# A change to a kernel

A Trainium2 kernel in raw Bass. Each change is traced through the code before it is run; then its result is given, and at the end why.

## The inputs

From the reference program:

~~~python
D_MODEL = 1024
BATCH = 1
SEQ = 1024
DEPTH = 1
DEC_BATCH = 1
DEC_SEQ = 256
PAST_LEN = 128
GRID_W = 64
BLOCK = 128
WINDOW = 128
ROPE_THETA = 10000.0
EPS = 1e-6
NEG_INF = -1e30
A_HEADS = 16
A_KV = 4
A_HD = 64
A_Q = A_HEADS * A_HD
A_KVW = A_KV * A_HD
B_HEADS = 8
B_KV = 2
B_HD = 128
B_Q = B_HEADS * B_HD
B_KVW = B_KV * B_HD
IN_COLS = A_Q + 2 * A_KVW + B_Q + 2 * B_KVW
IN_SPLITS = (A_Q, A_Q + A_KVW, A_Q + 2 * A_KVW, A_Q + 2 * A_KVW + B_Q, A_Q + 2 * A_KVW + B_Q + B_KVW)
N_BRANCH = 2
PK_HEADS = 8
N_KEYS = 128
N_EXPERTS = N_KEYS * N_KEYS
PK_DIM = 256
PK_HALF = PK_DIM // 2
PK_TOPK = 16
PEER_CHUNK = 128
kernel_name = 'hybrid_window_axial_peer_encoder'
_drawn_inputs = setup_inputs
def setup_inputs(seed: int = 0) -> dict:
    key = jax.random.key(seed)
    ks = jax.random.split(key, 20)
    f32 = jnp.float32
    D = D_MODEL
    def nrm(k, shape, scale):
        return jax.random.normal(k, shape, f32) * scale
    return {
        'x_prompt': nrm(ks[0], (BATCH, SEQ, D), 1.0),
        'x_sample': nrm(ks[1], (DEC_BATCH, DEC_SEQ, D), 1.0),
        'g_mix': 1.0 + nrm(ks[2], (DEPTH, D), 0.02),
        'w_in': nrm(ks[3], (DEPTH, D, IN_COLS), D ** -0.5),
        'w_gate': nrm(ks[4], (DEPTH, D, N_BRANCH * D), D ** -0.5),
        'b_gate': nrm(ks[5], (DEPTH, N_BRANCH * D), 0.02),
        'sink': nrm(ks[6], (DEPTH, A_HEADS), 0.5),
        'q_norm_g': 1.0 + nrm(ks[7], (DEPTH, B_HD), 0.02),
        'k_norm_g': 1.0 + nrm(ks[8], (DEPTH, B_HD), 0.02),
        'w_oa': nrm(ks[9], (DEPTH, A_Q, D), A_Q ** -0.5),
        'w_ob': nrm(ks[10], (DEPTH, B_Q, D), B_Q ** -0.5),
        'w_out': nrm(ks[11], (DEPTH, D, D), D ** -0.5),
        'g_ffn': 1.0 + nrm(ks[12], (DEPTH, D), 0.02),
        'w_query': nrm(ks[13], (DEPTH, D, PK_HEADS * PK_DIM), D ** -0.5),
        'sub_keys': nrm(ks[14], (DEPTH, PK_HEADS, 2, N_KEYS, PK_HALF), PK_HALF ** -0.5),
        'expert_u': nrm(ks[15], (DEPTH, N_EXPERTS, D), D ** -0.5),
        'expert_v': nrm(ks[16], (DEPTH, N_EXPERTS, D), PK_HEADS ** -0.5),
        'g_final': 1.0 + nrm(ks[17], (D,), 0.02),
    }
def setup_inputs(seed=0):
    import zlib
    import numpy as np
    out = dict(_drawn_inputs(seed))
    spreads = {}
    factors = {'g_mix': 4.646,
     'b_gate': 8.0,
     'sink': 8.0,
     'q_norm_g': 8.0,
     'k_norm_g': 8.0,
     'g_final': 8.251,
     'g_ffn': 8.0}
    for name, (base, spread) in spreads.items():
        noise = np.random.default_rng([zlib.crc32(name.encode()), seed]).standard_normal(out[name].shape)
        drawn = base * np.exp(spread * noise) if base else spread * noise
        out[name] = __import__('jax').numpy.asarray(drawn.astype(out[name].dtype))
    for name, factor in factors.items():
        out[name] = (out[name] * factor).astype(out[name].dtype)
    return out
~~~

## The kernel

This version passes the check below. Parts that the changes do not touch are left out, as marked.

~~~python
import concourse.bass as bass
from concourse import mybir
from contextlib import ExitStack
F32 = mybir.dt.float32
F32R = mybir.dt.float32r
BF16 = mybir.dt.bfloat16
I32 = mybir.dt.int32
U32 = mybir.dt.uint32
ALU = mybir.AluOpType
ACT = mybir.ActivationFunctionType
AXX = mybir.AxisListType.X
P = 128
D = 1024
KD = D // P
# ... lines 15 to 29 left out
HEADS, KEYS, TOPK = 8, 128, 16
SLOTS = HEADS * TOPK
Q = 32
class Chain:
    def __init__(self, eng, sem):
        self.eng, self.sem = eng, sem
# ... lines 36 to 43 left out
    def leave(self, trips):
        assert self.n == self.per, (self.n, self.per)
# ... lines 46 to 59 left out
    def sem(self, name):
        handle = self.nc.alloc_semaphore(name=f"{self.tag}_{name}")
        self.sems.append(handle)
        return handle
# ... lines 64 to 69 left out
CHUNKS = COLS // CW
ORDER = (2, 3, 4, 5, 0, 1, 6, 7, 8, 9)
CHUNKS_AHEAD = 3
class Hidden:
    def __init__(self, nc, m, kept, tile, experts, g_final, x2, out, ring):
# ... lines 75 to 85 left out
        self.dotted, self.gelued, self.weighted, self.added = (m.sem(n) for n in ("dotted", "gelued", "weighted", "added"))
# ... lines 87 to 100 left out
    def gather_upto(self, pool, slots):
        while self.gathered < slots:
# ... lines 103 to 122 left out
    def add_of(self, dve, s, group):
        nc = self.nc
        if s % group == 0:
            c = slice(s, s + group)
            dve.wait_ge(self.gelued, s + group)
# ... lines 128 to 149 left out
    def gelu(self, act, s, group):
        c = slice(s, s + group)
        act.wait_ge(self.dotted, s + group)
        self.nc.scalar.activation(self.ge[:, c], self.dot[:, c], ACT.Gelu).then_inc(self.gelued, group)
# ... lines 154 to 158 left out
class Plan:
# ... lines 160 to 175 left out
    def added_by(self, place):
        done = list(self.order())[:(place + 1) * self.total // self.places]
        return self.first + sum(stage == "add" for stage, s in done)
# ... lines 179 to 184 left out
    def act(self, bg, act, place):
        for s in self.gelus(place):
            bg.gelu(act, s, self.group)
    def pool(self, bg, pool, place):
        bg.gather_upto(pool, min(SLOTS, self.added_by(place) + bg.RING))
def phase_norm(nc, sems, tag, nt, x, g_mix, ident_d, ident, eps, const_ld, eps_set, hT, load_weights):
    with ExitStack() as ctx:
# ... lines 192 to 201 left out
        with nc.Block() as block:
# ... lines 203 to 252 left out
            def _(pe):
                pe.wait_ge(const_ld, 32)
                for t in range(nt):
# ... lines 256 to 258 left out
                    for k in range(KD):
                        last = nc.tensor.transpose(tp[:, t % 2, k * P:(k + 1) * P], ht[:, t % 2, k * P:(k + 1) * P], ident[:])
                    last.then_inc(h_transposed, 1)
def phase_project(nc, sems, tag, nt, x, g_mix, w_all, ident_d, proj, rope, k_norm_g, state_d, given=None, bg=None):
    with ExitStack() as ctx:
        m = Mem(nc, ctx, sems, tag)
        NL, RB, SIDES = (CHUNKS_AHEAD, 1, 1) if bg else (6, 2, 2)
        hT, w = given or (m.sb("hT", [P, KD, nt * P]), m.sb("w", [P, NL, KD, CW]))
# ... lines 267 to 300 left out
        UNITS = CHUNKS * nt
        plan = Plan(0, SLOTS, UNITS, 1, 1)
        STEP = 5 if nt > 4 else 3
        KEY_LAG = 5 if nt > 4 else 3
        def key_tile(u, stage_of_key):
            t, off = divmod(u - (4 * nt + 1) - stage_of_key, STEP)
            return t if off == 0 and 0 <= t < nt else None
        with nc.Block() as block:
            @block.sync
            def _(sp):
# ... lines 311 to 318 left out
                for u in range(UNITS):
                    c, t = divmod(u, nt)
# ... lines 321 to 343 left out
                if bg:
                    sp.wait_ge(mm_tile, nt * (CHUNKS - 1))
                    bg.load_last(sp, w[:, (CHUNKS - 2) % NL, :, :].rearrange("p (a k) c -> p a (k c)", k=KD // 4))
                    bg.store(sp)
                for s in range(SG):
                    sp.wait_ge(stored[s], 16 * len(range(s, UNITS, SG)))
# ... lines 350 to 359 left out
            def _(act):
                for u in range(UNITS):
                    c, t = divmod(u, nt)
# ... lines 363 to 388 left out
            def _(dve):
# ... lines 390 to 393 left out
                for u in range(UNITS):
                    c, t = divmod(u, nt)
# ... lines 396 to 434 left out
            def _(pe):
                for u in range(UNITS):
                    c, t = divmod(u, nt)
# ... lines 438 to 442 left out
                    for k in range(KD):
                        last = nc.tensor.matmul(acc[:, u % 4, :], hT[:, k, t * P:(t + 1) * P], w[:, c % NL, k, :],
                                                start=(k == 0), stop=(k == KD - 1))
# ... lines 446 to 473 left out
class Early:
    def __init__(self, nc, m, w):
        self.w0, self.ld, self.src = m.sb("w0", [P, KD, 512]), m.sem("ld"), w
    def load(self, sp):
        sp.dma_start(self.w0[:], self.src.rearrange("(k p) c -> p k c", p=P)[:, :, 0:512]).then_inc(self.ld, 16)
class Fills:
    def __init__(self, G, banks, hiding):
        self.number, self.engine, self.count = {}, [], []
        done = [0, 0]
        def add(name, side):
            self.number[name] = len(self.engine)
            done[side] += 1
            self.engine.append(side)
            self.count.append(done[side])
# ... lines 488 to 499 left out
        self.total = done
# ... lines 501 to 513 left out
    def done(self, *name):
        return self.count[self.number[name]]
def phase_attend(nc, tag, nt, proj, rope, masks, sink, q_norm_g, ident_d, state_d, mixed, bg=None, slots=0, early=None):
    sems = []
    with ExitStack() as ctx:
# ... lines 519 to 559 left out
        def target(name):
            kind, i = name[0], name[1]
            if kind == "q":
                return qT[:, i % 2, 4 * name[2]:4 * name[2] + 4, :]
            if kind == "a":
                return pT_a[:, name[2] % 2, :]
            if kind == "b":
                return pT_b[:, 512 * name[3]:512 * name[3] + min(512, KEYS_B - 512 * name[3])]
            return OT[:, 512 * name[2]:512 * name[2] + 512]
        def empty(eng, copy, mine, name):
            if fills.side(*name) != mine:
                return
            kind, i = name[0], name[1]
            eng.wait_ge(t_full, fills.at(*name) + 1)
            if kind == "q" and i >= 2:
                eng.wait_ge(sa_full, BH * (i - 1))
                eng.wait_ge(sb_full, BH * (i - 1))
            if kind == "a" and BH * i + name[2] // 2:
                eng.wait_ge(values_a, BH * i + name[2] // 2)
            if kind == "b" and BH * i + name[2]:
                eng.wait_ge(values_b, BH * i + name[2])
            if kind == "o" and i:
                eng.wait_ge(ot_stored, 16 * i)
            copy(target(name), source(name)).then_inc(t_free[mine], 1)
        with nc.Block() as block:
            @block.sync
            def _(sp):
# ... lines 587 to 608 left out
                for i in range(G):
# ... lines 610 to 616 left out
                    for name in (("o", i, 1), ("o", i, 3)):
                        sp.wait_ge(t_free[fills.side(*name)], fills.done(*name))
# ... lines 619 to 656 left out
            def _(act):
# ... lines 658 to 673 left out
                for i in range(G):
                    for g in range(BH):
# ... lines 676 to 688 left out
                        if bg and g in (1, 5):
                            bg.gelu(act, hidden(i, g - 1), 4)
# ... lines 691 to 773 left out
            def _(pe):
# ... lines 775 to 778 left out
                def moved(*name):
                    pe.wait_ge(t_free[fills.side(*name)], fills.done(*name))
# ... lines 781 to 848 left out
                for i in range(G):
                    for g in range(BH):
# ... lines 851 to 859 left out
                        for kind, j, c in fills.others(i, g, G):
                            (queries if kind == "q" else results)(j, c)
# ... lines 862 to 864 left out
def phase_merge(nc, tag, G, x, mixed, proj, b_gate, w_oa, w_ob, w_out, ident_d, x2, bg=None, first=0, early=None):
    sems = []
    with ExitStack() as ctx:
# ... lines 868 to 870 left out
        wa = (early.w0, m.sb("wa1", [P, KD, 512]))
        wb = tuple(m.sb(f"wb{h}", [P, KD, 512]) for h in range(2))
        wo = m.sb("wo", [P, KD, D])
# ... lines 874 to 897 left out
        with nc.Block() as block:
# ... lines 899 to 1013 left out
            def _(pe):
                def branch(i, h):
                    if h == 0:
                        pe.wait_ge(mix_ld[i % 2], 16 * (i // 2 + 1))
                    for br, w in enumerate((wa, wb)):
# ... lines 1019 to 1022 left out
                        for k in range(KD):
                            last = nc.tensor.matmul(Y[:, br, h * 512:h * 512 + 512],
                                                    mixT[:, i % 2, (br * KD + k) * P:(br * KD + k + 1) * P],
                                                    w[h][:, k, :], start=(k == 0), stop=(k == KD - 1))
                        last.then_inc(y_full, 1)
                def transpose(i):
# ... lines 1029 to 1033 left out
                    for k in range(KD):
                        last = nc.tensor.transpose(tb[:, k * P:(k + 1) * P], merged[:, k * P:(k + 1) * P], ident[:])
                    last.then_inc(m_transposed, 1)
                def project(i):
# ... lines 1038 to 1042 left out
                    for h in range(2):
                        for k in range(KD):
                            last = nc.tensor.matmul(Z[:, h * 512:h * 512 + 512], mT[:, k * P:(k + 1) * P],
                                                    wo[:, k, h * 512:h * 512 + 512], start=(k == 0), stop=(k == KD - 1))
# ... lines 1047 to 1049 left out
def phase_query(nc, tag, x2, g_ffn, w_query, sub_keys, ident_d, iota_d, kept, x_next, g_mix, first_ds, hT_next, w_first):
    sems = []
    with ExitStack() as ctx:
        m = Mem(nc, ctx, sems, tag)
        B = ST
        assert B == 2 and PT_ == HEADS
        ident, iota, gffn, gmix = m.sb("ident", [P, P]), m.sb("iota", [P, TOPK]), m.sb("gffn", [P, D]), m.sb("gmix", [P, D])
        wq, keys = m.sb("wq", [P, 2, KD, 512]), m.sb("keys", [P, 2 * HEADS, KEYS])
        eps = m.sb("eps", [P, 1])
        xn, h_, hT = m.sb("xn", [P, B, D]), m.sb("h", [P, B, D]), m.sb("hT", [P, KD, B * P])
# ... lines 1060 to 1064 left out
        rest = m.sb("rest", [P, B, 2, KEYS])
# ... lines 1066 to 1071 left out
        qp, sc = m.ps("qp", [P, 2, 2, B, P]), m.ps("sc", [P, 2, B, 2, KEYS])
# ... lines 1073 to 1083 left out
        with nc.Block() as block:
# ... lines 1085 to 1172 left out
            def _(dve):
                link = Chain(dve, chain)
                each = range(B)
                def top16(lists):
                    def top8(eight, scores):
                        for vals, index, *rows in lists:
                            last = nc.vector.max(vals[:, eight], rows[scores])
                        link(last)
                        for vals, index, *rows in lists:
                            last = nc.vector.max_index(index[:, eight], vals[:, eight], rows[scores])
                        return last
                    top8(slice(0, 8), 0)
                    for vals, index, scores, left in lists:
# ... lines 1186 to 1190 left out
                def choose(h):
# ... lines 1192 to 1215 left out
                    link(nc.vector.scalar_tensor_tensor(idx[:, :, h * TOPK:(h + 1) * TOPK], sel[:, :, 0, :], float(KEYS),
# ... lines 1217 to 1242 left out
            def _(pe):
                def query(h):
# ... lines 1245 to 1248 left out
                    for p in range(2):
                        c = (2 * (h % 2) + p) * P
                        for k in range(KD):
                            last = nc.tensor.matmul(qp[:, h % 2, p, :, :].rearrange("p b c -> p (b c)"), wq[:, h // 2 % 2, k, c:c + P],
                                                    hT[:, k, :], start=(k == 0), stop=(k == KD - 1))
# ... lines 1254 to 1262 left out
                def transpose_t(t):
# ... lines 1264 to 1266 left out
                    for k in range(KD):
# ... lines 1268 to 1270 left out
                for i in range(B):
                    pe.wait_ge(h_ready, i + 1)
                    for k in range(KD):
# ... lines 1274 to 1286 left out
GATHERED, DENSE = (0, 1, 2, 3, 4), (5, 6, 7)
NORM_ORDER = (0, 5, 6, 7, 1, 2, 3, 4)
TURNED = len(DENSE) * P
JB = 4
EXPERT_CHUNKS = KEYS // JB
PAIR = 2
STEPS = SLOTS // PAIR
BLOCK = 4
LEAD = 5
# ... lines 1296 to 1301 stand in the diff
    def advance(self, k, whole=True):
        for _ in range(k):
            if self.e == len(GATHERED) * (STEPS + 1):
                return
            n, g = divmod(self.e, STEPS + 1)
            self.e += 1
            self.on("step", n, g)
            if g == STEPS:
                self.on("close", n)
                continue
            octet, off = 8 * n + g // 8, g % 8
            heads = {5: (8, 9), 6: (10, 11), 7: (12,)}.get(octet, (octet + LEAD,) if octet > 7 else ())
            for turn, head in enumerate(heads):
                if head >= HEADS * len(GATHERED):
                    continue
                tile, h = divmod(head, HEADS)
                four = slice(h - 3, h + 1)
                if whole and off == 1 + 2 * turn:
                    self.pick(tile, h)
                if not whole and off in (1, 3):
                    self.on("choose", tile, h, off // 2)
                if h % 4 == 3 and off == 5:
                    self.on("decode", tile, four)
                if h % 4 == 3 and off == 6:
                    self.on("soften", tile, four)
                if h % 4 == 3 and off == 7:
                    self.on("gates", tile, four)
    def pick(self, tile, h):
        for part in range(2):
            self.on("choose", tile, h, part)
    def pick_dense(self, tile, h):
        self.pick(tile, h)
        if h % 4 == 3:
            self.on("decode", tile, slice(h - 3, h + 1))
    def walk(self):
        on, first, every = self.on, DENSE[0], slice(0, HEADS)
        ends = {0: 0, 1: 1, 3: 2, 5: 4, 7: 6}
        for v in range(38):
            if v < 32:
                on("query", v)
            if 1 <= v <= 32:
                on("spread_q", v - 1)
            if v == 1:
                on("late")
            if v % 2 == 0 and 2 <= v <= 32:
                on("scores", (v - 2) // 2)
            if v % 2 and 3 <= v <= 33:
                on("spread_s", (v - 3) // 2)
            h, at = divmod(v - 5, 4)
            if 0 <= h < HEADS and at == 0:
                self.pick(GATHERED[0], h)
                if h in ends:
                    on("decode", GATHERED[0], slice(ends[h], h + 1))
                    on("soften", GATHERED[0], slice(ends[h], h + 1))
            if 0 <= h < HEADS and at == 1 and h in ends:
                on("gates", GATHERED[0], slice(ends[h], h + 1))
# ... lines 1358 to 1361 left out
            if v >= 12:
                self.advance(1 + v % 2)
        done = 0
        def blocks(k):
            nonlocal done
            for _ in range(k):
                on("block", done)
                if done:
                    on("spread_b", done - 1)
                done += 1
        def turned(d):
            on("soften", first + d, every)
            self.advance(1)
# ... lines 1375 to 1399 stand in the diff
                on("gelu", last[1])
            elif last:
# ... lines 1402 to 1410 stand in the diff
                spent += cost[kind]
                self.advance(before + round(rest * min(1.0, spent / whole)) - self.e, False)
            if c == 0 or c == EXPERT_CHUNKS:
                settle()
                last = None
            if c < EXPERT_CHUNKS:
                on("mult", c)
# ... lines 1418 to 1424 stand in the diff
        BACK = RING // PAIR
        NQ = P // Q
        NG, ND = len(GATHERED), len(DENSE)
        ident, iota = m.sb("ident", [P, P]), m.sb("iota", [P, P])
        gfin, keys, eps = m.sb("gfin", [P, D]), m.sb("keys", [P, 2 * HEADS, KEYS]), m.sb("eps", [P, 1])
        ring, h2, xr = m.sb("ring", [P, RING, 2 * D]), m.sb("h2", [P, 2, D]), m.sb("xr", [P, D])
        junk = m.sb("junk", [P, 2, D], mybir.dt.bfloat16)
        ysq, yo = m.sb("ysq", [P, 2, D]), m.sb("yo", [P, D])
        hT0, area = m.sb("hT0", [P, KD, 512]), m.sb("area", [P, 16384])
        top, topi = m.sb("top", [P, 2, TOPK]), m.sb("topi", [P, 3, 2, 4, TOPK], U32)
        topb, table = m.sb("topb", [P, 2, 4, TOPK], BF16), m.sb("table", [P, 2, TOPK], BF16)
        rest = m.sb("rest", [P, 2, KEYS])
# ... lines 1437 to 1443 left out
        diag = m.sb("diag", [P, 2, PAIR, Q])
        scl = m.sb("scl", [P, SCL, 2 * KEYS])
        ij_sb, gd_sb, ijgT = m.sb("ij", [P, 2, SLOTS]), m.sb("gd", [P, SLOTS]), m.sb("ijgT", [P, 2, 3, P])
        fold, unfold = m.sb("fold", [P, Q]), m.sb("unfold", [P, 2, Q])
        stat, fin, last3 = m.sb("stat", [P, 3, NT]), m.sb("fin", [P, 3]), m.sb("last3", [P, 3, ND])
        wq = area[:, 0:8192].rearrange("p (b k c) -> p b k c", b=2, k=KD)
        hT1 = area[:, 8192:12288].rearrange("p (k c) -> p k c", k=KD)
# ... lines 1451 to 1455 left out
        built = area[:, 0:8192].rearrange("p (b c j t) -> p b c j t", b=2, c=EXPERT_CHUNKS, j=JB)
# ... lines 1457 to 1459 left out
        oacc = area[:, 0:3072].rearrange("p (t c) -> p t c", t=ND)
        gc = area[:, 3072:6144].rearrange("p (b k j t) -> p b k j t", b=2, k=TURNED // Q, j=JB)
        vt = area[:, 6144:10240].rearrange("p (h j c) -> p h j c", h=2, j=JB)
        ut = area[:, 10240:13312].rearrange("p (b k c) -> p b k c", b=3, k=KD)
        act_e = area[:, 13312:16384].rearrange("p (b j t) -> p b j t", b=2, j=JB)
# ... lines 1465 to 1468 left out
        dx = area[:, 10240:13312].rearrange("p (t c) -> p t c", t=ND)
        dsq = area[:, 13312:16384].rearrange("p (t c) -> p t c", t=ND)
        dy = area[:, 6144:9216].rearrange("p (t c) -> p t c", t=ND)
        acc, wk = m.ps("acc", [P, NQ, 512]), m.ps("wk", [P, 4, 512])
# ... lines 1473 to 1479 left out
        s_stored, built_stored = ([m.sem(f"{n}{b}") for b in range(2)] for n in ("s_stored", "built_stored"))
        scl_free, best_ready, exp_ready = (m.sem(n) for n in ("scl_free", "best_ready", "exp_ready"))
        heads_chosen = [m.sem(f"heads_chosen{n}") for n in range(NG)]
        ij_ready, ij_turned, ij_spread = (m.sem(n) for n in ("ij_ready", "ij_turned", "ij_spread"))
        a_ready, b_ready, gp_full, gp_spread = (m.sem(n) for n in ("a_ready", "b_ready", "gp_full", "gp_spread"))
        h_ld, row_ld = [m.sem(f"h_ld{b}") for b in range(2)], [m.sem(f"row_ld{r}") for r in range(RING)]
        gates_ready, dotted, gelued, weighted, diag_ready, used = (m.sem(n) for n in ("gates_ready", "dotted", "gelued", "weighted", "diag_ready", "used"))
# ... lines 1487 to 1492 stand in the diff
        def place(tile):
            return 1 if tile in DENSE else tile % 2 * 2
        order = []
        Turns(lambda what, *a: order.append(a[:2]) if what == "choose" and a[2] == 0 else None).walk()
        gate_order = []
        Turns(lambda what, *a: gate_order.extend([a] if what == "gates" and a[0] in GATHERED else [])).walk()
        def gates_upto(tile, h):
# ... lines 1500 to 1504 left out
        def vector_b(i):
            return i >= BLOCKS and i % 2 == 1
        def scalar_bs(count):
            return sum(not vector_b(i) for i in range(count))
        def kind_of(tile):
            return 0 if tile in GATHERED else 1 + (tile - DENSE[0]) % 2
# ... lines 1511 to 1523 left out
        with nc.Block() as block:
            @block.sync
            def _(sp):
                picked = 0
                def load_scores(i):
# ... lines 1529 to 1531 left out
                    at = NORM_ORDER.index(tile)
# ... lines 1533 to 1536 left out
                    sp.dma_start(scl[:, i % SCL, :], scores_d[h, at]).then_inc(scl_ld[i % SCL], 16)
# ... lines 1538 to 1544 left out
                def choose(tile, h, part):
                    nonlocal picked
# ... lines 1547 to 1549 left out
                def load_h(n):
# ... lines 1551 to 1554 left out
                    sp.dma_start(h2[:, n % 2, :], h_d[n - 1]).then_inc(h_ld[n % 2], 16)
# ... lines 1556 to 1561 left out
                        sp.dma_start(xr[:], x2[rows(n), :]).then_inc(xr_ld, 16)
                    if g == 6 and n:
                        store(n - 1)
                def store(n):
                    sp.wait_ge(yo_ready, n + 1)
                    sp.dma_start(out[rows(n), :], yo[:]).then_inc(out_stored, 16)
                def load_u(j):
                    if j < 3:
# ... lines 1570 to 1576 stand in the diff
                    sp.dma_start(vt[:, half, :, :], src[:, c * JB:(c + 1) * JB, at:at + 512]).then_inc(v_ld[half], 16)
# ... lines 1578 to 1587 stand in the diff
                    load_v(0, 1)
                def stage1(j):
                    if j + 3 < KEYS:
                        load_u(j + 3)
                def stage2(c, g):
# ... lines 1593 to 1598 stand in the diff
                        load_gates(c + 2)
                def finish():
                    sp.wait_ge(s1_full, KEYS)
                    sp.dma_start(dx, x2[DENSE[0] * P:, :].rearrange("(t p) c -> p t c", p=P)).then_inc(dx_ld, 16)
                    for t in range(ND):
                        sp.wait_ge(dx_ready, t + 1)
                        sp.dma_start(out[rows(DENSE[t]), :], dy[:, t, :]).then_inc(dx_stored, 16)
                def load_x(k):
# ... lines 1607 to 1620 left out
                for k in range(4, 8):
                    sp.wait_ge(h_ready, k + 1)
                    sp.dma_start(h_d[k - 4], hs_[:, k, :]).then_inc(h_stored, 16)
                walk(spread_s=spread_s, choose=choose, step=step, built=all_built, stage1=stage1, stage2=stage2,
# ... lines 1625 to 1627 left out
                sp.wait_ge(dx_stored, 16 * ND)
# ... lines 1629 to 1643 left out
            def _(act):
# ... lines 1645 to 1657 left out
                def spread_q(v):
                    b, p = divmod(v, 2)
# ... lines 1660 to 1662 left out
                    nc.scalar.copy(qT[:, b % 2, p, :], wk[:, v % 2, :]).then_inc(q_ready, 1)
                    if v % 8 == 7 and v // 8 + 2 < 4:
                        load_wq(act, v // 8 + 2)
                def spread_s(b):
                    h, grp = divmod(b, 2)
                    for x in range(2):
# ... lines 1669 to 1671 left out
                        nc.scalar.copy(scs[:, x, :], wk[:, 2 + x, :]).then_inc(s_ready, 1)
                        act.wait_ge(s_ready, 2 * b + x + 1)
                        at = 4 * grp + 2 * x
                        act.dma_start(scores_d[h, at:at + 2].rearrange("y p f -> p y f"),
                                      scs[:, x, :].rearrange("p (y f) -> p y f", y=2)).then_inc(s_stored[x], 16)
                def soften(tile, hs):
                    nonlocal softened
# ... lines 1679 to 1682 left out
                def turn(d):
                    act.wait_ge(ij_turned, d + 1)
                    if d >= 2:
                        act.wait_ge(gp_full, BLOCKS * (d - 1))
                        act.wait_ge(a_ready, BLOCKS * (d - 1))
                    nc.scalar.copy(ijgT[:, d % 2, :, :].rearrange("p a c -> p (a c)"), wk[:, 0, 0:3 * P]).then_inc(ij_spread, 1)
                def build_b(i):
                    d, k = divmod(i, BLOCKS)
                    if k == 0:
                        act.wait_ge(ij_spread, d + 1)
# ... lines 1693 to 1705 left out
                def spread_b(i):
                    k, t = divmod(i, Q // BLOCK)
# ... lines 1708 to 1710 left out
                    nc.scalar.copy(built[:, k % 2, :, :, BLOCK * t:BLOCK * t + BLOCK].rearrange("p c j t -> p (c j) t"),
                                   wk[:, 2 + i % 2, :].rearrange("p (t j) -> p j t", t=BLOCK)).then_inc(gp_spread, 1)
                    if t == Q // BLOCK - 1:
                        act.wait_ge(gp_spread, i + 1)
                        act.dma_start(gates_d.rearrange("c p k f -> p c k f")[:, :, k, :],
                                      built[:, k % 2, :, :, :].rearrange("p c j t -> p c (j t)")).then_inc(built_stored[k % 2], 16)
                def step(n, g):
                    if g < STEPS:
                        act.wait_ge(dotted, SLOTS * n + PAIR * (g + 1))
                        c = slice(PAIR * g, PAIR * (g + 1))
                        nc.scalar.activation(ge[:, c], dot[:, c], ACT.Gelu).then_inc(gelued, 1)
                    if g >= 1:
# ... lines 1723 to 1725 left out
                        act.wait_ge(gelued, STEPS * n + g)
# ... lines 1727 to 1736 left out
                    if n and g == 2:
                        norm_y(n)
                def close(n):
                    act.wait_ge(used, STEPS * (n + 1))
                    if n:
                        act.wait_ge(yo_ready, n)
                    nc.scalar.copy(parts, acc[:]).then_inc(parts_ready, 1)
                def norm_y(count):
# ... lines 1745 to 1759 stand in the diff
                        link(nc.scalar.activation(dsq[:, t, :], dx[:, t, :], ACT.Square, accum_out=last3[:, 0, t:t + 1]))
                        nc.scalar.activation(last3[:, 1, t:t + 1], last3[:, 0, t:t + 1], ACT.Sqrt, bias=eps[:], scale=1.0 / D
                                             ).then_inc(dx_root, 1)
                act.wait_ge(eps_set, 1)
                norm(0)
                for k in range(4):
                    norm(k + 1)
                    spread_h(k)
                for k in range(5, 8):
                    norm(k)
                walk(late=late, spread_q=spread_q, spread_s=spread_s, soften=soften, turn=turn, block=build_b, spread_b=spread_b, step=step,
                     close=close, gelu=gelu, finish=finish)
                norm_y(NG)
            @block.vector
            def _(dve):
# ... lines 1775 to 1780 left out
                def top16(lists):
                    def top8(eight, scores):
                        for vals, index, *some in lists:
                            last = nc.vector.max(vals[:, eight], some[scores])
                        link(last)
                        for vals, index, *some in lists:
                            last = nc.vector.max_index(index[:, eight], vals[:, eight], some[scores])
                        return last
                    top8(slice(0, 8), 0)
                    for vals, index, scores, left in lists:
# ... lines 1791 to 1793 left out
                def choose(tile, h, part):
                    nonlocal picked
                    c, kind = h % 4, kind_of(tile)
                    if part == 0:
                        dve.wait_ge(scl_ld[picked % SCL], 16 * (picked // SCL + 1))
                        top16([(top[:, p, :], topi[:, kind, p, c, :], scl[:, picked % SCL, p * KEYS:(p + 1) * KEYS], rest[:, p, :])
# ... lines 1800 to 1810 left out
                    top16([(best_of(tile)[:, h, :], pos[:, kind, 0, c, :], cand, crest)])
                def decode(tile, hs):
                    n, kind = hs.stop - hs.start, kind_of(tile)
                    c, square = slice(hs.start % 4, hs.start % 4 + n), [P, n, TOPK, TOPK]
                    nc.vector.tensor_copy(topb[:, :, c, :], topi[:, kind, :, c, :])
                    link(nc.vector.tensor_scalar(pos[:, kind, 1, c, :], pos[:, kind, 0, c, :], 3, None, ALU.logical_shift_right))
                    link(nc.vector.tensor_copy(posf[:, :, c, :], pos[:, kind, :, c, :]))
# ... lines 1818 to 1824 left out
                    if tile in DENSE:
                        if tile == DENSE[2] and hs.start == 0:
                            dve.wait_ge(ij_turned, 1)
                        to = ij_of(tile - DENSE[0])[:, :, cols]
# ... lines 1829 to 1836 left out
                    if tile in GATHERED:
                        link(nc.vector.scalar_tensor_tensor(idx[:, tile % 2, cols], to[:, 0, :], float(KEYS), to[:, 1, :], ALU.mult, ALU.add))
# ... lines 1839 to 1843 left out
                def gates(tile, hs):
                    nonlocal gated
                    gated += 1
                    to = gd_of(tile - DENSE[0]) if tile in DENSE else g2[:, tile % 2, :]
# ... lines 1848 to 1858 left out
                def build_a(i):
                    d, k = divmod(i, BLOCKS)
                    if k == 0:
                        dve.wait_ge(ij_spread, d + 1)
# ... lines 1863 to 1866 left out
                    if vector_b(i):
                        wide = [P, BLOCK, KEYS]
# ... lines 1869 to 1891 left out
                    dve.wait_ge(xr_ld, 16 * count)
                    dve.wait_ge(unfolded, count)
                    nc.vector.tensor_tensor(y, tb, xr[:], ALU.add).then_inc(y_ready, 1)
                def norm_y(count):
                    dve.wait_ge(root2, count)
                    link(nc.vector.reciprocal(fin[:, 2:3], fin[:, 1:2]))
                    if count > 1:
                        dve.wait_ge(out_stored, 16 * (count - 1))
# ... lines 1900 to 1906 stand in the diff
                def add(c, g):
                    half, t = divmod(g, ND)
                    o, to = 6 * c + g, oacc[:, t, half * 512:half * 512 + 512]
                    dve.wait_ge(s2_full, o + 1)
                    if c == 0:
                        nc.vector.tensor_copy(to, wk[:, 2 + o % 2, :]).then_inc(added, 1)
                    else:
                        dve.wait_ge(added, o - 5)
                        nc.vector.tensor_tensor(to, to, wk[:, 2 + o % 2, :], ALU.add).then_inc(added, 1)
                def finish():
                    dve.wait_ge(dx_ld, 16)
                    dve.wait_ge(added, 6 * EXPERT_CHUNKS)
                    for t in range(ND):
                        nc.vector.tensor_tensor(dx[:, t, :], dx[:, t, :], oacc[:, t, :], ALU.add).then_inc(dx_added, 1)
                    for t in range(ND):
# ... lines 1922 to 1927 left out
                for k in range(8):
                    norm(k)
                dve.wait_ge(const_ld, 5 * 16)
                nc.vector.tensor_scalar(table[:, 0, :], iota[:, 0:TOPK], 1.0, None, ALU.add)
                link(nc.vector.tensor_scalar(table[:, 1, :], iota[:, 0:TOPK], 1.0 / HALF_ROWS, None, ALU.mult))
                walk(choose=choose, decode=decode, soften=soften, gates=gates, turn=turn, block=build_a, step=step, mult=mult, add=add, finish=finish)
                add_x(NG)
# ... lines 1935 to 1940 stand in the diff
                        pe.wait_ge(hT_ready, k - 1)
                    for c in range(KD):
                        last = nc.tensor.transpose(acc[:, 2 * (k % 2) + c // 4, c % 4 * P:(c % 4 + 1) * P], normed(k)[:, c * P:(c + 1) * P], ident[:])
                    last.then_inc(h_transposed, 1)
                def late():
                    for k in range(4, 8):
                        transpose_h(k)
                def query(v):
                    b, p = divmod(v, 2)
                    h, grp = divmod(b, 2)
# ... lines 1951 to 1957 left out
                    for k in range(KD):
                        last = nc.tensor.matmul(wk[:, v % 2, :], wq[:, h // 2 % 2, k, at:at + P], (hT1 if grp else hT0)[:, k, :],
                                                start=(k == 0), stop=(k == KD - 1))
                    last.then_inc(q_full, 1)
                def scores(b):
# ... lines 1963 to 1965 left out
                    for x in range(2):
                        if b:
                            pe.wait_ge(s_ready, 2 * b + x - 1)
                        for tile in range(2):
                            for p in range(2):
                                at = (2 * x + tile) * P
                                last = nc.tensor.matmul(wk[:, 2 + x, (2 * tile + p) * P:(2 * tile + p + 1) * P], qT[:, b % 2, p, at:at + P],
# ... lines 1973 to 1980 stand in the diff
                        last = nc.tensor.transpose(wk[:, 0, a * P:(a + 1) * P], x, ident[:])
                    last.then_inc(ij_turned, 1)
                def block_(i):
                    pe.wait_ge(a_ready, i + 1)
                    pe.wait_ge(b_ready, scalar_bs(i + 1))
                    if i < 2:
                        pe.wait_ge(s_ready, 32)
                    else:
                        pe.wait_ge(gp_spread, i - 1)
                    for c in range(BLOCK):
                        last = nc.tensor.matmul(wk[:, 2 + i % 2, c * KEYS:(c + 1) * KEYS], onehot_a[:, i % 2 * BLOCK + c, :],
                                                onehot_b[:, i % 2, c, :], start=True, stop=True)
                    last.then_inc(gp_full, 1)
                def step(n, g):
# ... lines 1995 to 1999 left out
                    for half in range(2):
                        for c in range(PAIR):
                            s = PAIR * (g - 1) + c
                            for part in range(NQ):
                                k, at = slice(Q * part, Q * part + Q), Q * (2 * half + c)
                                last = nc.tensor.matmul(acc[at:at + Q, part, :], diag[k, (g - 1) % 2, c, :],
                                                        ring[k, s % RING, D + half * 512:D + half * 512 + 512],
                                                        start=(g == 1), stop=(g == STEPS))
                    last.then_inc(used, 1)
                def close(n):
                    pe.wait_ge(parts_ready, n + 1)
                    for half in range(2):
                        for part in range(NQ):
                            last = nc.tensor.matmul(tb[Q * part:Q * part + Q, half * 512:half * 512 + 512],
# ... lines 2014 to 2023 stand in the diff
                                                start=(k == 0), stop=(k == KD - 1))
                    last.then_inc(s1_full, 1)
                def stage2(c, g):
                    half, t = divmod(g, ND)
                    o = 6 * c + g
                    if g == 0:
                        pe.wait_ge(multed, c + 1)
                    if t == 0:
                        pe.wait_ge(v_ld[half], 16 * (c + 1))
                    if o < 2:
                        pe.wait_ge(gp_spread, ND * BLOCKS)
                    else:
                        pe.wait_ge(added, o - 1)
                    for j in range(JB):
                        last = nc.tensor.matmul(wk[:, 2 + o % 2, :], act_e[:, c % 2, j, t * P:(t + 1) * P], vt[:, half, j, :],
                                                start=(j == 0), stop=(j == JB - 1))
                    last.then_inc(s2_full, 1)
# ... lines 2041 to 2043 left out
                walk(late=late, query=query, scores=scores, turn=turn, block=block_, step=step, close=close, stage1=stage1, stage2=stage2)
def build(nc, x, g_mix, w_all, b_gate, sink, q_norm_g, k_norm_g, w_oa, w_ob, w_out, g_ffn, w_query,
          sub_keys, experts, u_turned, g_final, rope, masks, ident, iota, fold, unfold, out):
    def scratch(name, shape, dt=F32):
        return nc.dram_tensor(name, shape, dt, kind="Internal").ap()
    proj, mixed, x2 = scratch("proj_dram", (TOK, COLS)), scratch("mixed_dram", (TOK, 2 * D)), scratch("x2_dram", (TOK, D))
    kept = [scratch("kept_h_dram", (TOK, D)), scratch("kept_idx_dram", (TOK, SLOTS), I32), scratch("kept_g_dram", (TOK, SLOTS))]
    def parts(prompt):
        rows = slice(SAMPLE, TOK) if prompt else slice(0, SAMPLE)
        tag, nt = ("prompt", PT_) if prompt else ("sample", ST)
        state = (scratch(tag + "_kta_dram", (P, AKV, (nt + 2) * P)), scratch(tag + "_ktb_dram", (P, BKV, nt * P)),
                 scratch(tag + "_rb_dram", (P, nt, NB_)))
        return tag, nt, state, [ap[rows, :] for ap in (x, proj, mixed, x2, out, rope, masks)], [ap[rows, :] for ap in kept]
    def attend(part, *hidden):
        tag, nt, state, (x_, proj_, mixed_, x2_, out_, rope_, masks_), kept_ = part
        phase_attend(nc, tag + "_att", nt, proj_, rope_, masks_, sink, q_norm_g, ident, state, mixed_, *hidden)
    def merge(part, *hidden):
        tag, nt, state, (x_, proj_, mixed_, x2_, out_, rope_, masks_), kept_ = part
        phase_merge(nc, tag + "_mrg", nt, x_, mixed_, proj_, b_gate, w_oa, w_ob, w_out, ident, x2_, *hidden)
    def project(part, given, bg):
        tag, nt, state, (x_, proj_, mixed_, x2_, out_, rope_, masks_), kept_ = part
        sems = []
        phase_project(nc, sems, tag + "_proj", nt, x_, g_mix, w_all, ident, proj_, rope_, k_norm_g, state, given, bg)
        release(nc, sems)
    def mix(part):
# ... lines 2069 to 2075 stand in the diff
        def __enter__(self):
            tag, nt, state, (x_, proj_, mixed_, x2_, out_, rope_, masks_), kept_ = self.part
            return Hidden(nc, Mem(nc, self.ctx, self.sems, f"{tag}_hid{self.tile}"), kept_, self.tile, experts, g_final, x2_, out_,
                          self.ring)
        def __exit__(self, *failed):
            self.ctx.close()
            release(nc, self.sems)
    sample, prompt = parts(False), parts(True)
# ... lines 2084 to 2087 left out
    with ExitStack() as normed:
        m = Mem(nc, normed, sems, "normed")
        given = m.sb("hT", [P, KD, PT_ * P]), m.sb("w", [P, CHUNKS_AHEAD, KD, CW])
# ... lines 2091 to 2102 left out
def kernel(x_prompt, x_sample, g_mix, w_in, w_gate, b_gate, sink, q_norm_g, k_norm_g, w_oa, w_ob, w_out,
# ... lines 2104 to 2123 left out
    fold = np.tile(np.eye(Q, dtype=np.float32), (P // Q, 1))
    unfold = np.zeros((P, 2, Q), np.float32)
    for half in range(2):
        unfold[2 * Q * half:2 * Q * (half + 1), half, :] = fold[:2 * Q]
    arrays = {
# ... lines 2129 to 2132 left out
        "sub_keys": np.asarray(sub_keys)[0].reshape(2 * HEADS, KEYS, P).transpose(2, 0, 1),
        "experts": np.concatenate([expert_u[0], expert_v[0]], 1),
        "u_turned": np.asarray(expert_u)[0].reshape(KEYS, KEYS, KD, P).transpose(1, 3, 2, 0).reshape(KEYS, P, D),
# ... lines 2136 to 2141 left out
    for name, a in arrays.items():
        a = np.ascontiguousarray(a)
        ins[f"in_{name}_dram"] = a
        args.append(nc.dram_tensor(f"in_{name}_dram", a.shape, F32, kind="ExternalInput").ap())
    args.append(nc.dram_tensor("out_0_dram", (TOK, D), F32, kind="ExternalOutput").ap())
# ... lines 2147 to 2149 left out
~~~

## The check

Each version is built for the chip and then run in the instruction-level simulator with its race detector on. The run must end, and the outputs must be finite and agree with the reference within bounds. A version can fail by a data race, a semaphore race, a deadlock, NaN or inf, wrong values, a read of memory that it has not written, or a refusal by the build. The simulator fills memory that was never written with NaN and refuses most reads of bytes that still belong to an earlier tile.

## Change 1, to the kernel above

~~~diff
--- before.py
+++ after.py
@@ -1296,6 +1296,11 @@
 ROW, HALF_ROWS = 16, 8
 CANDS = ROW + (HALF_ROWS - 1) * HALF_ROWS + TOPK - HALF_ROWS
 BLOCKS = P // BLOCK
+AHEAD = tuple(range(0, EXPERT_CHUNKS, 4))
+UNITS = [JB * c + u for c in AHEAD for u in range(JB)]
+UNITS += [j for j in range(KEYS) if j // JB not in AHEAD]
+def last_unit(c):
+    return UNITS.index(JB * c + JB - 1) + 1
 class Turns:
     def __init__(self, on):
         self.on, self.e = on, 0
@@ -1375,25 +1380,41 @@
             on("gates", first + d, every)
             on("turn", d)
             self.advance(1)
+        unit = gelued = 0
+        def gelu_ahead():
+            nonlocal gelued
+            while gelued < unit:
+                on("gelu", gelued)
+                gelued += 1
+        def unit_ahead():
+            nonlocal unit
+            on("stage1", unit)
+            gelu_ahead()
+            unit += 1
         turned(0)
         for k in range(HEADS):
             self.pick_dense(first + 2, k)
             for _ in range(2):
                 blocks(2)
                 self.advance(1)
+                if k >= 2:
+                    unit_ahead()
+                self.advance(1)
         for d in (1, 2):
+            gelu_ahead()
             turned(d)
-            for k in range(BLOCKS // 4):
+            for k in range(BLOCKS // 2):
                 blocks(2)
-                self.advance(k % 2 if d == 1 else 1)
-                blocks(2)
-                self.advance(1 - k % 2)
+                self.advance(1)
+                if (k * 5 + 5) // 8 > k * 5 // 8:
+                    unit_ahead()
+        gelu_ahead()
         on("spread_b", done - 1)
         on("built")
-        assert done == len(DENSE) * BLOCKS
+        assert done == len(DENSE) * BLOCKS and unit == JB * len(AHEAD)
         before, rest = self.e, len(GATHERED) * (STEPS + 1) - self.e
         cost = {"1": 5.2, "2": 3.5}
-        whole = EXPERT_CHUNKS * (4 * cost["1"] + 6 * cost["2"])
+        whole = (EXPERT_CHUNKS - len(AHEAD)) * 4 * cost["1"] + EXPERT_CHUNKS * 6 * cost["2"]
         spent, last = 0.0, None
         def settle():
             if last and last[0] == "1":
@@ -1402,9 +1423,9 @@
                 on("add", *last[1:])
         for c in range(EXPERT_CHUNKS + 1):
             for kind, u in (("1", 0), ("1", 1), ("2", 0), ("2", 1), ("1", 2), ("2", 2), ("2", 3), ("1", 3), ("2", 4), ("2", 5)):
-                if c == (EXPERT_CHUNKS if kind == "1" else 0):
+                if (c == EXPERT_CHUNKS or c in AHEAD) if kind == "1" else c == 0:
                     continue
-                unit = ("1", JB * c + u) if kind == "1" else ("2", c - 1, u)
+                unit = ("1", UNITS.index(JB * c + u)) if kind == "1" else ("2", c - 1, u)
                 on("stage1" if kind == "1" else "stage2", *unit[1:])
                 settle()
                 last = unit
@@ -1418,7 +1439,7 @@
         on("finish")
         self.advance(rest, False)
 def phase_mixed(nc, tag, x2, g_ffn, w_query, sub_keys, experts, u_turned, g_final, ident_d, iota_d, fold_d, unfold_d,
-                scores_d, h_d, gates_d, out):
+                scores_d, h_d, gates_d, acts_d, out):
     with ExitStack() as ctx:
         m = Mem(nc, ctx, [], tag)
         RING, SCL = 8, 3
@@ -1487,6 +1508,7 @@
         xr_ld, parts_ready, unfolded, y_ready, root2 = (m.sem(n) for n in ("xr_ld", "parts_ready", "unfolded", "y_ready", "root2"))
         yo_ready, out_stored = m.sem("yo_ready"), m.sem("out_stored")
         u_ld, v_ld, gc_ld = [m.sem(f"u_ld{b}") for b in range(3)], [m.sem(f"v_ld{b}") for b in range(2)], [m.sem(f"gc_ld{b}") for b in range(2)]
+        act_stored, act_ld = m.sem("act_stored"), m.sem("act_ld")
         s1_full, ge_ready, multed, s2_full, added = (m.sem(n) for n in ("s1_full", "ge_ready", "multed", "s2_full", "added"))
         dx_ld, dx_added, dx_root, dx_ready, dx_stored = (m.sem(n) for n in ("dx_ld", "dx_added", "dx_root", "dx_ready", "dx_stored"))
         act_chain, chain = m.sem("act_chain"), m.sem("chain")
@@ -1570,7 +1592,7 @@
                         sp.wait_ge(s_full, 32)
                     else:
                         sp.wait_ge(s1_full, j - 2)
-                    sp.dma_start(ut[:, j % 3, :, :], u_turned[j].rearrange("p (k c) -> p k c", k=KD)).then_inc(u_ld[j % 3], 16)
+                    sp.dma_start(ut[:, j % 3, :, :], u_turned[UNITS[j]].rearrange("p (k c) -> p k c", k=KD)).then_inc(u_ld[j % 3], 16)
                 def load_v(c, half):
                     src = experts.rearrange("(i j) c -> i j c", j=KEYS)
                     at = D + half * 512
@@ -1578,10 +1600,14 @@
                 def load_gates(c):
                     sp.dma_start(gc[:, c % 2, :, :, :].rearrange("p k j t -> p k (j t)"),
                                  gates_d[c]).then_inc(gc_ld[c % 2], 16)
+                def load_act(c):
+                    sp.wait_ge(act_stored, 16 * len(AHEAD))
+                    sp.dma_start(act_e[:, c % 2, :, :], acts_d[AHEAD.index(c)]).then_inc(act_ld, 16)
                 def all_built():
                     for b in range(2):
                         sp.wait_ge(built_stored[b], 16 * (TURNED // Q // 2))
                     load_gates(0)
+                    load_act(0)
                     load_gates(1)
                     sp.wait_ge(gp_full, ND * BLOCKS)
                     load_v(0, 0)
@@ -1593,6 +1619,8 @@
                     if g % 3 == 2 and c + 1 < EXPERT_CHUNKS:
                         sp.wait_ge(s2_full, 6 * c + g + 1)
                         load_v(c + 1, g // 3)
+                    if g == 5 and c + 2 in AHEAD:
+                        load_act(c + 2)
                 def mult(c):
                     if c + 2 < EXPERT_CHUNKS:
                         sp.wait_ge(multed, c + 1)
@@ -1745,15 +1773,24 @@
                     act.wait_ge(y_ready, count)
                     link(nc.scalar.activation(sqj, y, ACT.Square, accum_out=fin[:, 0:1]))
                     nc.scalar.activation(fin[:, 1:2], fin[:, 0:1], ACT.Sqrt, bias=eps[:], scale=1.0 / D).then_inc(root2, 1)
-                def gelu(j):
-                    c = j // JB
-                    act.wait_ge(s1_full, j + 1)
-                    if j == 0:
+                def gelu(q):
+                    c, u = divmod(UNITS[q], JB)
+                    act.wait_ge(s1_full, q + 1)
+                    if q == 0:
                         for x in range(2):
                             act.wait_ge(s_stored[x], 16 * 16)
-                    if j % JB == 0 and c >= 2:
-                        act.wait_ge(s2_full, 6 * (c - 1))
-                    nc.scalar.activation(act_e[:, c % 2, j % JB, :], wk[:, j % 2, 0:TURNED], ACT.Gelu).then_inc(ge_ready, 1)
+                    if c in AHEAD:
+                        b = 0
+                        if u == 0 and q:
+                            act.wait_ge(act_stored, 16 * (q // JB))
+                    else:
+                        b = c % 2
+                        if u == 0 and c >= 2:
+                            act.wait_ge(s2_full, 6 * (c - 1))
+                    nc.scalar.activation(act_e[:, b, u, :], wk[:, q % 2, 0:TURNED], ACT.Gelu).then_inc(ge_ready, 1)
+                    if c in AHEAD and u == JB - 1:
+                        act.wait_ge(ge_ready, q + 1)
+                        act.dma_start(acts_d[q // JB], act_e[:, 0, :, :]).then_inc(act_stored, 16)
                 def finish():
                     for t in range(ND):
                         act.wait_ge(dx_added, t + 1)
@@ -1900,7 +1937,10 @@
                     nc.vector.scalar_tensor_tensor(yo[:], y, fin[:, 2:3], gfin[:], ALU.mult, ALU.mult).then_inc(yo_ready, 1)
                     dve.wait_ge(yo_ready, count)
                 def mult(c):
-                    dve.wait_ge(ge_ready, JB * (c + 1))
+                    if c in AHEAD:
+                        dve.wait_ge(act_ld, 16 * (AHEAD.index(c) + 1))
+                    else:
+                        dve.wait_ge(ge_ready, last_unit(c))
                     dve.wait_ge(gc_ld[c % 2], 16 * (c // 2 + 1))
                     e = act_e[:, c % 2, :, :].rearrange("p j (k t) -> p j k t", t=Q)
                     nc.vector.tensor_tensor(e, e, gc[:, c % 2, :, :, :].rearrange("p k j t -> p j k t"), ALU.mult).then_inc(multed, 1)
@@ -1935,6 +1975,7 @@
                 norm_y(NG)
             @block.tensor
             def _(pe):
+                units = turned = 0
                 def transpose_h(k):
                     pe.wait_ge(h_ready, k + 1)
                     if k >= 2:
@@ -1973,8 +2014,12 @@
                                                         keys[:, b // 2 * 2 + p, :], start=True, stop=True)
                         last.then_inc(s_full, 1)
                 def turn(d):
+                    nonlocal turned
+                    turned = d + 1
                     pe.wait_ge(ij_ready, d + 1)
                     pe.wait_ge(q_ready, 32)
+                    if units:
+                        pe.wait_ge(ge_ready, units)
                     if d:
                         pe.wait_ge(ij_spread, d)
                     for a, x in enumerate((ij_of(d)[:, 0, :], ij_of(d)[:, 1, :], gd_of(d))):
@@ -2014,10 +2059,12 @@
                                                     unfold[:, half, :], parts[:, part, :], start=True, stop=True)
                     last.then_inc(unfolded, 1)
                 def stage1(j):
+                    nonlocal units
+                    units = j + 1
                     pe.wait_ge(u_ld[j % 3], 16 * (j // 3 + 1))
-                    if j < 2:
-                        pe.wait_ge(ij_spread, ND)
-                    else:
+                    if j % 2 == 0:
+                        pe.wait_ge(ij_spread, turned)
+                    if j >= 2:
                         pe.wait_ge(ge_ready, j - 1)
                     for k in range(KD):
                         last = nc.tensor.matmul(wk[:, j % 2, 0:TURNED], ut[:, j % 3, k, :], hT_dense[:, k, :],
@@ -2069,7 +2116,8 @@
         tag, nt, state, (x_, proj_, mixed_, x2_, out_, rope_, masks_), kept_ = part
         phase_mixed(nc, tag + "_exp", x2_, g_ffn, w_query, sub_keys, experts, u_turned, g_final, ident, iota, fold, unfold,
                     scratch("scores_dram", (HEADS, PT_, P, 2 * KEYS)), scratch("h_dram", (len(GATHERED) - 1, P, D)),
-                    scratch("gates_dram", (EXPERT_CHUNKS, P, TURNED // Q, JB * Q)), out_)
+                    scratch("gates_dram", (EXPERT_CHUNKS, P, TURNED // Q, JB * Q)),
+                    scratch("acts_dram", (len(AHEAD), P, JB, TURNED)), out_)
     class Hiding:
         def __init__(self, part, tile, ring):
             self.part, self.tile, self.ring, self.ctx, self.sems = part, tile, ring, ExitStack(), []
~~~

### Trace

Step 1. Hunks in order.
- Module level: `AHEAD` = 0,4,…,28 (8 chunks). `UNITS` lists 32 key columns of those chunks, then the other 96. `last_unit(c)` is added.
- `walk`: `unit_ahead` and `gelu_ahead` emit stage1/gelu among the blocks. There are more `advance` calls, and an assert on `unit`.
- Main loop: skips type 1 for chunks in `AHEAD` and maps units through `UNITS.index`. `whole` is recomputed.
- `phase_mixed`: new DRAM `acts_d` and semaphores `act_stored`, `act_ld`.
- SP: `u_turned[UNITS[j]]`, `load_act`, and calls in `all_built` and `stage2`.
- ACT `gelu`: slot 0 of `act_e` for ahead chunks, then a store DMA.
- DVE `mult`: waits `act_ld` or `last_unit(c)`.
- PE: `units`/`turned` counters and changed waits in `turn` and `stage1` (wk banks 0 and 1).
- Caller: `acts_dram` (8, P, 4, 384).

Step 2. Do the counts fit the asserts? First loop: 8 × 2 × `blocks(2)` = 32 = `BLOCKS`; units for k = 2..7, twice each, 12. For d = 1, 2: 16 × 2 = 32 blocks each, and `(k * 5 + 5) // 8 > k * 5 // 8` holds floor(80/8) = 10 times. Total blocks 96, units 12 + 20 = 32 = 4 × 8. The assert holds.

Step 3. Does the faster `advance` break the switch to `whole=False`? From the printed lines, the v loop advances 13 + 26 = 39. Then: `turned(0)` 41, first loop +32 = 73, `turned(1)` 75, +16 = 91, `turned(2)` 93, +16 = 109. The next e is 109 = (n 1, g 44), off 4. Whole mode would pick both parts at off 1; split mode emits part 0 at off 1 and part 1 at off 3. Starting at off 4 duplicates and drops nothing. A start at off 2 or 3 would repeat part 1. Lines 1358 to 1361 are left out, so an advance there cannot be excluded.

Step 4. Can a dense `soften`/`gates` pair fall between a gathered soften (off 6) and its gates (off 7), upsetting counters such as `gated`? At `turned(1)` the last e is 72: g 7, off 7, octet 8, head 13, h = 5, and h % 4 is 1, so no soften was emitted. At `turned(2)` the last e is 90: g 25, off 1, so head 15's gates have already been emitted. At `turned(0)` no octet-5 head has begun (last e 38). The pairs stay whole.

Step 5. Banks wk 0 and 1. Query copies: PE `turn` waits `q_ready, 32` before any unit. Bank 0 is also the target of `turn`.
- stage1(0) waits `ij_spread, turned` = 1, so ACT has copied turn 0 out. stage1(1) writes bank 1, which `turn` never uses.
- stage1(2) waits ge_ready ≥ 1: gelu(0) has read bank 0.
- turn(1): units = 12, waits ge_ready ≥ 12. `gelu_ahead()` stands before `turned(d)`, so gelu(11) is already emitted. stage1(12) is even and waits ij_spread ≥ 2.
- turn(2): units = 22, then stage1(22) waits ij_spread ≥ 3.
ACT reading one bank while PE writes the other is no collision, since the Trainium skill's PSUM page states collision per bank × quadrant. Blocks use banks 2 and 3.

Step 6. Cycle of waits? In `unit_ahead`, stage1(j) comes before gelu(j-1), but gelus up to j-2 were emitted earlier, exactly what `ge_ready, j - 1` needs. SP's stage1(j) calls load_u(j+3), which waits s1_full ≥ j+1, met by PE's handler of the same event. PE's own u_ld need was issued at event j-3. Each wait points to the same or an earlier event, so no cycle forms. Where load_u(0..2) is issued is left out; it is not in `all_built`, and its condition is only `s_full, 32`.

Step 7. Does moving the ut/act_e use ahead of the blocks touch live area bytes? `built` is 0:8192. ut is 10240:13312 and act_e 13312:16384. The hT1 and score-phase readers end by s_full 32; gelu(0) waits `s_stored[x], 16 * 16`. The one-hot views are in left-out lines. `load_v` into 6144:10240 carries the `gp_full` wait, which fits a one-hot view in that range, clear of both. No printed line shows an overlap.

Step 8. Slot 0 during the ahead phase. gelu(0..3) write act_e[:, 0, 0..3]; at u = 3 ACT waits ge_ready ≥ 4, then stores to acts_d[0]. gelu(4): q = 4, waits act_stored ≥ 16, so the DMA has finished reading. Last: q = 31 waits ge_ready 32 and stores acts_d[7]; act_stored reaches 128. Only one store is in flight at a time, so the shared semaphore is exact. load_act(0) waits 128 before overwriting slot 0, which also orders the DRAM reads.

Step 9. Main loop. c = 0: no units, `mult(0)` waits act_ld ≥ 16 and gc_ld. c = 1: `UNITS.index(4)` = 32, gelu(32) writes slot 1, previously unused by act_e; `last_unit(1)` = 36. stage1(32) waits ge_ready ≥ 31. Chunk 2 writes slot 0 after s2_full ≥ 6, so chunk 0 was consumed. Chunk 4: SP at stage2(2, 5) waits s2_full ≥ 18 (the `g % 3 == 2` branch), then load_act(4) fills slot 0 as acts_d[1]; mult(4) waits act_ld ≥ 32. Chunk 5 goes to slot 1 after s2_full ≥ 24. Chunk 6 goes to slot 0 after s2_full ≥ 30, chunk 4 being used. Last load: c + 2 = 28 at c = 26. Chunk 31 is not ahead: last_unit = 128. Each load_act follows the mult of the previous ahead chunk through s2_full, so act_ld counts are unambiguous.

Step 10. Are the values aligned? u_turned[UNITS[j]] yields key column JB·c + u; gelu stores it at slot u of chunk c, matching gates_d[c] and the v slice c·JB. u_ld still uses position j, with load_u(j) behind s1_full ≥ j-2. Correct.

Step 11. Legality and names. The new DMAs move fp32 SBUF↔DRAM from ACT and SP, both ordinary HWDGE copies, with equal shapes [P, 4, 384]. `UNITS` in phase_project is a local. `nonlocal` targets exist in `walk` and in the tensor block. SBUF does not grow. `whole` = 96·5.2 + 192·3.5 equals the final `spent`.

Step 12. No printed line yields a fault. The riskiest access is reuse of act_e slot 0 by gelu, store and load; it is closed by `act_stored, 16 * (q // JB)`, `act_stored, 16 * len(AHEAD)` and the s2_full wait before load_act. Remaining doubt lies in the unseen area views, the first load_u calls, and the denser gathered schedule. The forecast is that it passes.

Verdict before the run: it passes the check (chance of passing: 83 in 100).

### Result

The version passed the check. It also gave the right result on a Trainium2 chip.

## Why change 1 passed

A near version deadlocked:

~~~text
DeadlockException: Deadlock detected!
simulate(): machine quiescent with 7 timeline(s) still parked — deadlock:
  Core 0: PE waits for ACT, ACT waits for PE.
  Core 0: PE is stuck at I-30550 (EventSemaphore, just before kernel.py:2021): prompt_exp_ge_ready (Sem178) is 11 and must be >= 12. ACT I-19709 (Activation, kernel.py:1785) would add 1, but comes 39 instructions after I-19649, where ACT is stuck; 116 more instructions would add to it.
[cut]
~~~

From that version to this one:

~~~diff
--- before.py
+++ after.py
@@ -1381,10 +1381,14 @@
             on("turn", d)
             self.advance(1)
-        unit = 0
+        unit = gelued = 0
+        def gelu_ahead():
+            nonlocal gelued
+            while gelued < unit:
+                on("gelu", gelued)
+                gelued += 1
         def unit_ahead():
             nonlocal unit
             on("stage1", unit)
-            if unit:
-                on("gelu", unit - 1)
+            gelu_ahead()
             unit += 1
         turned(0)
@@ -1398,4 +1402,5 @@
                 self.advance(1)
         for d in (1, 2):
+            gelu_ahead()
             turned(d)
             for k in range(BLOCKS // 2):
@@ -1404,5 +1409,5 @@
                 if (k * 5 + 5) // 8 > k * 5 // 8:
                     unit_ahead()
-        on("gelu", unit - 1)
+        gelu_ahead()
         on("spread_b", done - 1)
         on("built")
~~~

The easiest place to break is PE's `turn(1)`. The first block loop emits 12 units, so PE waits `ge_ready, units` = 12 before transposing into bank 0. ACT must therefore issue gelu(11) before its own `turn(1)`, because that handler waits `ij_turned, d + 1` = 2, which PE raises only at the end of its turn. The line that keeps this right is `gelu_ahead()` placed before `turned(d)`. At `turned(2)` it likewise emits gelu(21) for the wait on 22.

The near version emitted only `gelu`, `unit - 1` after each later stage1. When stage1(11) was out, the last gelu was gelu(10). The message shows this: `prompt_exp_ge_ready` is 11 and must be >= 12, PE waits for ACT, and ACT for PE. The missing Activation comes 39 instructions after the one ACT is stuck at; that one is likely the `ij_turned` wait, which the message does not name.

The counter `gelued` also stops `unit_ahead` from emitting gelu(11) a second time after the turn.

The rule comes from the code and the message: on an in-order instruction stream, the increment another engine is waiting for must precede any wait that only that engine's later instructions can satisfy. The check and the chip run both passed.

The trace in hindsight. Step 5 decided it: turn(1) "waits ge_ready ≥ 12" and "`gelu_ahead()` stands before `turned(d)`", the very line whose absence deadlocked the near version. Step 6 adds the lag inside `unit_ahead`. Recounted: 32 units (12 + 10 + 10), e = 39, 41, 73, 75, 91, 93, 109, act_stored 128, last_unit(1) = 36. Steps 3 (lines 1358 to 1361), 6 (the first load_u calls) and 7 (the one-hot views, whose place was guessed) rested on left-out lines; the pass settles these doubts for the simulator, and the right chip result agrees. Step 12 names slot 0 of act_e as the riskiest access, while the near version broke at the turn.

To carry over. When work with a lagged consumer is moved ahead of a handler in which two engines wait on each other, count the consumer increments already issued at that handler and compare them with the count the handler waits for.
